# A change to a kernel

A Trainium2 kernel in Tile. Each change is traced through the code before it is run; then its result is given, and at the end why.

## The inputs

From the reference program:

~~~python
D_MODEL = 1024
BATCH = 1
SEQ = 1024
DEPTH = 1
CTX_LEN = 256
GRID_W = 64
D_F = D_MODEL // 2
N_FG = 4
FG = D_F // N_FG
D_M = D_MODEL // 2
N_H = 4
DH = D_M // N_H
CHUNK = 64
CONV_K = 3
N_GATE_KINDS = 4
FORGET_BIAS_LO = 3.0
FORGET_BIAS_HI = 6.0
N_BRANCH = 2
N_EXPERTS = 16
CAP_FACTOR = 2
D_FF_E = D_MODEL
EPS = 1e-6
OFF_F = 0
OFF_QK = OFF_F + D_F
OFF_V = OFF_QK + 2 * D_M
OFF_O = OFF_V + D_M
OFF_G = OFF_O + D_M
OFF_BR = OFF_G + N_GATE_KINDS * N_H
IN_COLS = OFF_BR + N_BRANCH * D_MODEL
kernel_name = 'hybrid_fourier_mlstm_ec_block'
_drawn_inputs = setup_inputs
def setup_inputs(seed: int = 0) -> dict:
    key = jax.random.key(seed)
    ks = jax.random.split(key, 20)
    nrm = jax.random.normal
    forget = jnp.linspace(FORGET_BIAS_LO, FORGET_BIAS_HI, N_H)
    zeros_h = jnp.zeros((N_H,))
    gate_base = jnp.stack([zeros_h, forget, zeros_h, forget])
    return {
        'x': nrm(ks[0], (BATCH, SEQ, D_MODEL), jnp.float32),
        'c': nrm(ks[1], (BATCH, D_MODEL), jnp.float32),
        'ctx': nrm(ks[2], (BATCH, CTX_LEN, D_MODEL), jnp.float32),
        'c_ctx': nrm(ks[3], (D_MODEL,), jnp.float32),
        'w_ada': nrm(ks[4], (DEPTH, D_MODEL, 6 * D_MODEL), jnp.float32) * (0.5 * D_MODEL ** -0.5),
        'b_ada': nrm(ks[5], (DEPTH, 6 * D_MODEL), jnp.float32) * 0.02,
        'g_norm1': 1.0 + 0.02 * nrm(ks[6], (DEPTH, D_MODEL), jnp.float32),
        'w_in': nrm(ks[7], (DEPTH, D_MODEL, IN_COLS), jnp.float32) * D_MODEL ** -0.5,
        'b_gates': gate_base[None] + 0.1 * nrm(ks[8], (DEPTH, N_GATE_KINDS, N_H), jnp.float32),
        'w_conv': nrm(ks[9], (DEPTH, CONV_K, CONV_K, 2 * D_M), jnp.float32) * (1.0 / CONV_K),
        'w_fourier': nrm(ks[10], (DEPTH, D_F, D_MODEL), jnp.float32) * D_F ** -0.5,
        'w_mlstm': nrm(ks[11], (DEPTH, D_M, D_MODEL), jnp.float32) * D_M ** -0.5,
        'w_out': nrm(ks[12], (DEPTH, D_MODEL, D_MODEL), jnp.float32) * D_MODEL ** -0.5,
        'g_norm2': 1.0 + 0.02 * nrm(ks[13], (DEPTH, D_MODEL), jnp.float32),
        'w_router': nrm(ks[14], (DEPTH, D_MODEL, N_EXPERTS), jnp.float32) * D_MODEL ** -0.5,
        'w_gate_e': nrm(ks[15], (DEPTH, N_EXPERTS, D_MODEL, D_FF_E), jnp.float32) * D_MODEL ** -0.5,
        'w_up_e': nrm(ks[16], (DEPTH, N_EXPERTS, D_MODEL, D_FF_E), jnp.float32) * D_MODEL ** -0.5,
        'w_down_e': nrm(ks[17], (DEPTH, N_EXPERTS, D_FF_E, D_MODEL), jnp.float32) * D_FF_E ** -0.5,
        'g_final': 1.0 + 0.02 * nrm(ks[18], (D_MODEL,), jnp.float32),
    }
def setup_inputs(seed=0):
    import zlib
    import numpy as np
    out = dict(_drawn_inputs(seed))
    spreads = {}
    factors = {'ctx': 7.632,
     'c_ctx': 6.975,
     'b_ada': 3.786,
     'g_norm1': 8.0,
     'g_norm2': 8.0,
     'g_final': 2.906}
    for name, (base, spread) in spreads.items():
        noise = np.random.default_rng([zlib.crc32(name.encode()), seed]).standard_normal(out[name].shape)
        drawn = base * np.exp(spread * noise) if base else spread * noise
        out[name] = __import__('jax').numpy.asarray(drawn.astype(out[name].dtype))
    for name, factor in factors.items():
        out[name] = (out[name] * factor).astype(out[name].dtype)
    return out
~~~

## The kernel

This version passes the check below. Parts that the changes do not touch are left out, as marked.

~~~python
import math
from contextlib import ExitStack
from functools import partial
import numpy as np
import concourse.bass as bass
import concourse.tile as tile
from concourse import mybir
from concourse._compat import with_exitstack
F32 = mybir.dt.float32
F32R = mybir.dt.float32r
BF16 = mybir.dt.bfloat16
I32 = mybir.dt.int32
AF = mybir.ActivationFunctionType
ALU = mybir.AluOpType
AX = mybir.AxisListType
PSUM = bass.MemoryType.PSUM
DRAM = bass.MemoryType.DRAM
D = 1024
T = 1024
TC = 256
NH = 4
DH = 128
NE = 16
CAP = 128
EPS = 1e-6
NEG = -1e30
KSCALE = float(np.float32(DH ** -0.5))
C_ID, C_SEL2, C_ONE, C_COS, C_SIN, C_MF, C_MB, C_TRI, C_IOTA, C_TOK, C_S16 = (
    0, 128, 130, 258, 386, 514, 642, 770, 898, 1026, 1042)
C_N = 1058
C_EARLY = 258
OFFP = 128.0
@with_exitstack
def hybrid_block(ctx: ExitStack, tc: tile.TileContext, I, out, taps=None):
# ... lines 35 to 37 left out
    class Engine:
        def __init__(self, eng):
            self.eng, self.last = eng, None
        def __getattr__(self, name):
            def call(*a, **k):
                r = getattr(self.eng, name)(*a, **k)
                if self in keep:
                    if self.last is not None:
                        after(r, self.last)
                    self.last = r
                return r
            return call
    def keep_order(*engines):
        keep[:] = engines
        for e in engines:
            e.last = None
    def after(a, b):
        tc.add_manual_dep(a.ins, b.ins.name,
                          mybir.DependencyInfo(mybir.DependencyClass.NoSync, mybir.DependencyReason.DATA),
                          reason="order")
    V, A, PE = Engine(nc.vector), Engine(nc.scalar), Engine(nc.tensor)
    SP, G = Engine(nc.sync), nc.gpsimd
    def tap(name, ap, idx=None):
        if name in taps:
            t = taps[name]
            SP.dma_start(t if idx is None else t[idx], ap)
    pool = lambda name, bufs, **kw: ctx.enter_context(tc.tile_pool(name=name, bufs=bufs, **kw))
    cp = pool("cp", 1)
# ... lines 66 to 71 left out
    def nm(s):
        n_uid[0] += 1
        return f"{s}_{n_uid[0]}"
    SLOTS = dict(X=(16, 4096), s4=(12, 4224), row=(6, 5120), pad=(2, 4752), wr=(2, 4224), wq=(2, 4224), wh=(3, 4096), wl=(2, 4096), wx=(1, 4096))
    def slot(tag):
        def get(shape, dt=F32, n=tag):
            return sp.tile(shape, dt, name=nm(n), tag=tag, bufs=SLOTS[tag][0])
        return get
    xs_, s4, row, padt, wr_, wq_, wh_, wl_, wx_ = (
        slot(t) for t in ("X", "s4", "row", "pad", "wr", "wq", "wh", "wl", "wx"))
    whi = lambda shape, dt=F32R: wh_(shape, dt)
    n_lo, n_wr = [0], [0]
    def wr(shape, dt=F32, n="wr"):
        n_wr[0] += 1
        return (wr_, wq_)[n_wr[0] % 2](shape, dt, n)
    def wlo(shape, dt=F32R):
        n_lo[0] += 1
        return (wl_, wl_, wx_)[n_lo[0] % 3](shape, dt)
    def mm(n="mm"):
        return pm.tile([128, 512], F32, name=nm(n), tag="mm", bufs=4)
    def ml(n="ml"):
        return pl.tile([128, 512], F32, name=nm(n), tag="ml", bufs=4)
    def small(shape, n, dt=F32, bufs=2):
        return sm.tile(shape, dt, name=nm(n), tag=n, bufs=bufs)
    def stg(shape, dt=F32):
        return sm.tile(shape, dt, name=nm("stg"), tag="stg", bufs=2)
    def split(hi, lo, src):
        a = A.copy(hi, src)
        return a, V.tensor_sub(lo, src, hi.bitcast(F32))
    def mm3(o, ah, al, bh, bl, start, stop):
        PE.matmul(o, ah, bh, start=start, stop=False)
        PE.matmul(o, ah, bl, start=False, stop=False)
        PE.matmul(o, al, bh, start=False, stop=stop)
    side = []
    def spawn(g, wait=0):
        side.append([g, wait])
    def tick(n=1):
        for _ in range(n):
            for e in list(side):
                if e[1] > 0:
                    e[1] -= 1
                elif next(e[0], "end") == "end":
                    side.remove(e)
    def drain(*names):
        while side:
            tick()
    cst = cp.tile([128, C_N], F32, name="cst")
    ccr = cp.tile([128, 8, 2], F32, name="ccr")
    SP.dma_start(ccr, I["cc"])
    vec = cp.tile([128, 16 + 8 + 72], F32, name="vec")
# ... lines 122 to 131 left out
    trib, oneb = cp.tile([128, 128], BF16, name="trib"), cp.tile([128, 128], BF16, name="oneb")
    G.memset(oneb, 1.0)
    eps = cp.tile([128, 1], F32, name="eps")
    V.memset(eps, EPS)
    cs = cp.tile([128, 8, 32], F32, name="cs")
    V.memset(cs, 0.0)
    A.activation(cs[:, :, 0:2], ccr, AF.Silu)
    def rms_cols(acc, rs):
        m = acc.shape[-1] // 128
        p = ml("ssq")
        for i in range(m):
            PE.matmul(p[:, i:i + 1], acc[:, 128 * i:128 * i + 128], ones[:, 0:1], start=True, stop=True)
        A.activation(rs[:, 0:m], p[:, 0:m], AF.Sqrt, bias=eps, scale=1.0 / D)
        V.reciprocal(rs[:, 0:m], rs[:, 0:m])
    def rms_rows(rs, m):
        p = ml("rb")
        for i in range(m):
            PE.matmul(p[:, 128 * i:128 * i + 128], rs[:, i:i + 1].to_broadcast([128, 128]), ident,
                      start=True, stop=True)
        return p[:, 0:128 * m]
    def keep_warm(n):
        p = ml("fill")
        for _ in range(n):
            PE.matmul(p, oneb, oneb[:, None, :].to_broadcast([128, 4, 128]), start=True, stop=True)
    shc = cp.tile([128, 8, 2, 2], F32, name="shc")
    gsc = cp.tile([128, 8, 2], F32, name="gsc")
    Hh, Hl = [], []
    WARM = [36, 6, 6, 6, 4]
    k0w = []
    def wk0(i):
        r = wr([128, 2, 384])
        SP.dma_start(r, I["wk0"][i])
        k0w.append(r)
    adaw = {}
    def ada1_load(dc):
        adaw[dc] = []
        for kh in range(2):
            r = xs_([128, 4, 256], n="ada")
            SP.dma_start(r, I["ada1"][dc, kh])
            adaw[dc] += [r[:, i, :] for i in range(4)]
    def ada1(dc, ks=range(8)):
        if 0 in ks:
            adap[dc] = ml("ada")
        for k in ks:
            j = k % 4
            PE.matmul(adap[dc][32 * j:32 * j + 32, 0:256], cs[:, k, :], adaw[dc][k], start=(k < 4), stop=(k >= 4),
                      tile_position=(0, 32 * j))
    def ada1_copy(dc):
        adar[dc] = stg([128, 256])
        A.copy(adar[dc], adap[dc][:, 0:256])
    def ada1_cols(dc):
        p, R = adap.pop(dc), adar.pop(dc)
        for kd in range(2):
            PE.matmul(p[:, 256 + 2 * kd:258 + 2 * kd], R[:, 128 * kd:128 * kd + 128], sel2, start=True, stop=True)
        b = bada.rearrange("p (a b) -> p a b", b=8)[:, :, dc:dc + 1]
        V.tensor_add(shc[:, dc], p[:, 256:260].rearrange("p (a b) -> p a b", b=2), b.to_broadcast([128, 2, 2]))
        V.tensor_scalar(gsc[:, dc, :], shc[:, dc, 1, :], 1.0, gn1[:, dc:dc + 1], op0=ALU.add, op1=ALU.mult)
    def h_mul(dc, s=slice(0, T), r=None):
        V.tensor_mul(xt[dc][:, s], xt[dc][:, s], rb[:, s] if r is None else r)
    def h_prep(dc, s=slice(0, T)):
        if dc == len(Hh):
            Hh.append(xs_([128, T], F32R, "Hh"))
            Hl.append(xs_([128, T], F32R, "Hl"))
        A.activation(xt[dc][:, s], xt[dc][:, s], AF.Identity, bias=shc[:, dc, 0, 0:1], scale=gsc[:, dc, 0:1])
        split(Hh[dc][:, s], Hl[dc][:, s], xt[dc][:, s])
        tap("hx", xt[dc][:, s], (dc, slice(0, 128), s))
    def k0_split(i):
        k0h[i], k0l[i] = whi([128, 2, 384]), wlo([128, 2, 384])
        split(k0h[i], k0l[i], k0w[i])
    def k0_part(dc, hs=(0, 1), pss=range(3)):
        uh, ul = k0h[dc // 2], k0l[dc // 2]
        kk = dc % 2
        for ps in pss:
            for (g, h), o in zip(g1, acc_k):
                if h in hs:
                    PE.matmul(o, (uh, ul, uh)[ps][:, kk, 128 * g:128 * g + 128],
                              (Hh, Hh, Hl)[ps][dc][:, 512 * h:512 * h + 512],
                              start=(dc == 0 and ps == 0), stop=(dc == 7 and ps == 2))
    g1 = [(g, h) for g in range(3) for h in range(2)]
    half = [slice(0, 512), slice(512, 1024)]
    adap, adar, k0h, k0l = {}, {}, {}, {}
    rs = [small([128, 4], "rs") for _ in range(2)]
    SP.dma_start(cst[:, 0:C_EARLY], I["cst"][:, 0:C_EARLY])
    xt = [s4([128, T], n="xt") for _ in range(8)]
    rb = row([128, T], n="rb")
    acc = row([128, T], n="acc")
    def x_load(h):
        for k in range(8):
            SP.dma_start(xt[k][:, half[h]], I["xT"][k][:, half[h]])
    x_load(0)
    ada1_load(0)
    wk0(0)
    ada1_load(1)
    x_load(1)
    ada1_load(2)
    wk0(1)
    ada1_load(3)
    keep_order(V, A, PE)
    sq = [{}, {}]
    def square(h, k):
        sq[h][k] = acc[:, half[h]] if k == 0 else (whi, stg)[k % 2]([128, 512], F32)
        A.activation(sq[h][k], xt[k][:, half[h]], AF.Square)
    def add(h, k):
        V.tensor_add(acc[:, half[h]], acc[:, half[h]], sq[h][k])
    square(0, 0)
    for k in range(1, 8):
        square(0, k)
        add(0, k)
    A.activation(rs[0][:, 0:1], eps, AF.Sqrt)
    keep_warm(WARM[0])
    ada1(0, range(4))
    rms_cols(acc[:, half[0]], rs[0])
    ada1(0, range(4, 8))
    ada1_load(4)
    ada1_copy(0)
    r = rms_rows(rs[0], 4)
    h_mul(0, half[0], r)
    ada1_cols(0)
    h_mul(1, half[0], r)
    h_mul(2, half[0], r)
    k0_split(0)
    for k in range(8):
        sq[1][k] = acc[:, half[1]] if k == 0 else (row if k < 5 else stg if k == 7 else whi)([128, 512], F32)
    sx = [xt[k][:, half[1]] for k in range(8)]
    def square(k):
        A.activation(sq[1][k], sx[k], AF.Square)
    def plus(e, a, b):
        e.tensor_add(sq[1][a], sq[1][a], sq[1][b])
    for k in range(3):
        G.tensor_mul(sq[1][k], sx[k], sx[k])
        if k:
            plus(G, 0, k)
    keep_warm(WARM[1])
    h_prep(0, half[0])
    A.copy(rb[:, half[0]], r)
    acc_k = [mm("k0") for _ in range(4)] + [ml("k0") for _ in range(2)]
    ada1(1, range(4))
    k0_part(0, (0,))
    ada1(1, range(4, 8))
    ada1_load(5)
    square(3)
    square(4)
    ada1_copy(1)
    keep_warm(WARM[2])
    V.tensor_mul(sq[1][5], sx[5], sx[5])
    ada1_cols(1)
    plus(V, 3, 4)
    plus(V, 3, 5)
    h_prep(1, half[0])
    square(6)
    square(7)
    plus(V, 0, 3)
    plus(V, 6, 7)
    plus(V, 0, 6)
    keep_warm(WARM[3])
    k0_part(1, (0,))
    ada1(2)
    ada1_load(6)
    k0h[1], k0l[1] = whi([128, 2, 384]), wlo([128, 2, 384])
    split(k0h[1], k0l[1], k0w[1])
    ada1_copy(2)
    rms_cols(acc[:, half[1]], rs[1])
    ada1_cols(2)
    r = rms_rows(rs[1], 4)
    h_mul(0, half[1], r)
    h_prep(2, half[0])
    h_mul(1, half[1], r)
    h_prep(0, half[1])
    keep_warm(WARM[4])
    k0_part(2, (0,))
    h_mul(2, half[1], r)
    h_prep(1, half[1])
    ada1(3)
    ada1_load(7)
    ada1_copy(3)
    k0_part(0, (1,))
    ada1_cols(3)
    h_prep(2, half[1])
    A.copy(rb[:, half[1]], r)
    k0_part(1, (1,))
    h_mul(3)
    ada1(4)
    ada1_copy(4)
    h_prep(3)
    k0_part(2, (1,))
    ada1_cols(4)
    h_mul(4)
    wk0(2)
    cxt = []
    Ch = [s4([128, 4, TC], F32R, "Ch") for _ in range(2)]
    Cl = [s4([128, 4, TC], F32R, "Cl") for _ in range(2)]
    accc = row([128, TC], n="accc")
    def ctx_load():
        for i in range(2):
            t = row([128, 4, TC], n="cxt")
            SP.dma_start(t, I["ctxT"][i])
            cxt.extend([t[:, j, :] for j in range(4)])
    def ctx_squares(ks):
        for k in ks:
            q = accc if k == 0 else padt([128, TC], n="sq")
            A.activation(q, cxt[k], AF.Square)
            if k:
                V.tensor_add(accc, accc, q)
    def ctx_h(k):
        V.tensor_mul(cxt[k], cxt[k], rbc)
        A.activation(cxt[k], cxt[k], AF.Identity, bias=shc[:, k, 0, 1:2], scale=gsc[:, k, 1:2])
        split(Ch[k // 4][:, k % 4, :], Cl[k // 4][:, k % 4, :], cxt[k])
    W = {}
    def fetch(name, src, shape):
        r = wr(shape)
        SP.dma_start(r, src)
        wh, wl = whi(shape), wlo(shape)
        split(wh, wl, r)
        W[name] = (wh, wl)
    for dc in range(3, 8):
        if dc == 3:
            ctx_load()
        if dc == 4:
            wk0(3)
        if dc == 5:
            SP.dma_start(cst[:, C_EARLY:C_N], I["cst"][:, C_EARLY:C_N])
        if dc + 2 < 8:
            ada1(dc + 2)
            ada1_copy(dc + 2)
        if dc + 2 < 8:
            h_mul(dc + 2)
        k0_part(dc, pss=range(1))
        if dc + 2 < 8:
            ada1_cols(dc + 2)
        if dc + 1 < 8:
            h_prep(dc + 1)
        if dc in (3, 5):
            k0_split(dc // 2 + 1)
        if 3 <= dc <= 6:
            ctx_squares(range(2 * dc - 6, 2 * dc - 4))
        k0_part(dc, pss=range(1, 3))
        if dc == 6:
            rms_cols(accc, rs[0])
            fetch(("w", 7), I["wt"][7], [128, 8, 128])
    rbc = row([128, TC], n="rbc")
    A.copy(rbc, rms_rows(rs[0], 2))
    keep_order()
    qkD = dr.tile([128, 8, 8, 128], F32, name="qkD")
    ktD = dr.tile([128, 10, 4, 128], F32, name="ktD")
    vD = [dr.tile([128, 516], F32, name=f"vD{t}") for t in range(10)]
    def k_tok(src, nt, t0, h):
        st = s4([128, nt, 128], n="ktok")
        for b in range(0, nt, 4):
            m = min(4, nt - b)
            p = ml("ktr")
            for j in range(m):
                PE.transpose(p[:, 128 * j:128 * j + 128], src[:, 128 * (b + j):128 * (b + j) + 128], ident)
            A.copy(st[:, b:b + m, :], p[:, :128 * m].rearrange("p (a b) -> p a b", b=128))
            yield
        SP.dma_start(ktD[:, t0:t0 + nt, h, :], st)
    def conv_x(ti, pad):
        ca = s4([128, 16, 64], n="ca")
        caf = ca.rearrange("p r c -> p (r c)")
        for j in range(9):
            src = pad[:, j // 3:j // 3 + 16, j % 3:j % 3 + 64]
            w = wcv[:, 9 * ti + j:9 * ti + j + 1]
            if j == 0:
                V.tensor_scalar(ca, src, w, None, op0=ALU.mult)
            else:
                V.scalar_tensor_tensor(ca, src, w, ca, op0=ALU.mult, op1=ALU.add)
            if j in (2, 5):
                yield
        A.activation(caf, caf, AF.Silu)
        SP.dma_start(qkD[:, :, ti, :], caf.rearrange("p (t j) -> p t j", j=128))
        tap("qk", caf, ti)
        if ti >= 4:
            spawn(k_tok(caf, 8, 2, ti - 4), 2)
        yield
    def conv_c(h, pad):
        ti = 4 + h
        ca = s4([128, 256], n="ca")
        V.tensor_scalar(ca, pad[:, 0:256], wcv[:, 9 * ti + 3:9 * ti + 4], None, op0=ALU.mult)
        for j in (1, 2):
            V.scalar_tensor_tensor(ca, pad[:, j:j + 256], wcv[:, 9 * ti + 3 + j:9 * ti + 4 + j], ca,
                                   op0=ALU.mult, op1=ALU.add)
        A.activation(ca, ca, AF.Silu)
        spawn(k_tok(ca, 2, 0, h), 2)
        yield
    convs = []
    def conv_run():
        while True:
            if convs:
                c = convs.pop(0)
                if c is None:
                    return
                yield from c
            else:
                yield
    def pad_x(get=padt):
        pad = get([128, 18, 66], n="pad")
        G.memset(pad, 0.0)
        return pad
    def pad_fill(pad, h, o):
        A.copy(pad[:, 1 + 8 * h:9 + 8 * h, 1:65], o.rearrange("p (r c) -> p r c", c=64))
    for g in range(3):
        pad = pad_x() if g < 2 else None
        if g < 2:
            for h in range(2):
                pad_fill(pad, h, acc_k[2 * g + h])
            convs.append(conv_x(4 + g, pad))
    spawn(conv_run())
    G.tensor_copy(trib, triS)
    def px_half(name, h, o):
        wh, wl = W[name]
        s = slice(512 * h, 512 * h + 512)
        for k in range(8):
            mm3(o, wh[:, k, :], wl[:, k, :], Hh[k][:, s], Hl[k][:, s], k == 0, k == 7)
    pad2 = pad_x(row)
    for h in range(2):
        pad_fill(pad2, h, acc_k[4 + h])
    convs.append(conv_x(6, pad2))
    padc = []
    def ctx_k(name, h):
        wh, wl = W[name]
        o = mm("pc")
        for k in range(8):
            mm3(o[:, :256], wh[:, k, :], wl[:, k, :], Ch[k // 4][:, k % 4, :], Cl[k // 4][:, k % 4, :],
                k == 0, k == 7)
        if h == 0:
            padc.append(row([128, 4, 258], n="padc"))
            G.memset(padc[0][:, :, 0:258:257], 0.0)
        A.copy(padc[0][:, h, 1:257], o[:, :256])
        convs.append(conv_c(h, padc[0][:, h, :]))
    def qk_tile(name, ti):
        pad = pad_x(row if ti == 7 else padt)
        for h in range(2):
            o = mm("px")
            px_half(name, h, o)
            pad_fill(pad, h, o)
            if h == 1:
                convs.append(conv_x(ti, pad))
            tick()
    vgh, vgl = {}, {}
    def vg_fetch(hf):
        for i in range(2):
            r = wr([128, 4, 264])
            SP.dma_start(r, I["wvg"][hf, i])
            get = (s4, row)[hf]
            vgh[hf, i], vgl[hf, i] = get([128, 4, 264], F32R, "vgh"), get([128, 4, 264], F32R, "vgl")
            c, d = split(vgh[hf, i].rearrange("p a b -> p (a b)"), vgl[hf, i].rearrange("p a b -> p (a b)"),
                         r.rearrange("p a b -> p (a b)"))
            if hf == 0:
                after(c, A.last)
                after(d, V.last)
# ... lines 481 to 495 left out
    def vg_tile(hf, t):
        o = mm("vg")
        for k in range(8):
            if t < 2:
                a, b = (z[k // 4][:, k % 4, 128 * t:128 * t + 128] for z in (Ch, Cl))
            else:
                a, b = (z[k][:, 128 * (t - 2):128 * (t - 2) + 128] for z in (Hh, Hl))
            mm3(o[:, :264], a, b, vgh[hf, k // 4][:, k % 4, :], vgl[hf, k // 4][:, k % 4, :], k == 0, k == 7)
        if len(vts) % 4 == 0:
# ... lines 505 to 507 left out
        vts.append(vt)
        A.copy(vt[:, :, 0:128], o[:, 0:256].rearrange("p (a b) -> p a b", b=128))
        A.copy(Gt[:, t, 8 * hf:8 * hf + 8], o[:, 256:264])
        SP.dma_start(vD[t][:, 258 * hf:258 * hf + 258], vt.rearrange("p a b -> p (a b)"))
    vs = []
# ... lines 513 to 520 left out
    for h in range(4):
        if h < 3:
            ctx_k(("c", h), h)
        else:
            ctx_k(("w", 7), 3)
        if h == 0:
# ... lines 527 to 545 left out
    rD = dr.tile([8, 8, 128], F32, name="rD")
    dD = dr.tile([8, 8, 128], F32, name="dD")
    def row_store(dst, d, src):
        SP.dma_start(dst[:, 4 * d:4 * d + 4, :].rearrange("t r j -> r t j"),
                     src[:, 256:1280].rearrange("r (t j) -> r t j", j=128))
    dnD = dr.tile([2, 4, 10], F32, name="dnD")
    def rows():
        V.tensor_add(Gt, Gt, bg[:, None, :].to_broadcast([128, 10, 16]))
        for d in range(2):
            A.activation(ls[:, :, d, :], g5[:, :, d, 1, :], AF.Abs)
        A.activation(ls, ls, AF.Exp, scale=-1.0)
        A.activation(ls, ls, AF.Ln, bias=1.0)
        G.memset(zc, 1.0)
        G.memset(zc[0:32, 0:1], 0.0)
        G.memset(zc[32:64, 127:128], 0.0)
        yield
        IR, FR = row([64, 1280], n="IR"), row([64, 1280], n="FR")
        for t0 in (0, 4, 8):
# ... lines 564 to 572 left out
            for j in range(m):
                PE.transpose(p[:, 128 * j:128 * j + 128], gp[:, j].rearrange("p a b c -> p (a b c)"), ident)
            A.copy(IR[:, 128 * t0:128 * (t0 + m)], p[0:64, :128 * m])
            A.copy(FR[:, 128 * t0:128 * (t0 + m)], p[64:128, :128 * m])
        yield
        cum, mr = row([64, 1280], n="cum"), row([64, 1280], n="mr")
        V.tensor_tensor_scan(mr[0:32, :], FR[0:32, :], IR[0:32, :], 0.0, op0=ALU.add, op1=ALU.max)
        V.tensor_tensor_scan(mr[32:64, 255::-1], FR[32:64, 255::-1], IR[32:64, 255::-1], 0.0,
                             op0=ALU.add, op1=ALU.max)
        V.tensor_tensor_scan(mr[32:64, 1279:255:-1], FR[32:64, 1279:255:-1], IR[32:64, 1279:255:-1],
                             mr[32:64, 0:1], op0=ALU.add, op1=ALU.max)
        yield
        for t in range(10):
            s = slice(128 * t, 128 * t + 128)
            V.tensor_tensor_scan(cum[0:32, s], zc[0:32, :], FR[0:32, s], 0.0, op0=ALU.mult, op1=ALU.add)
            sr = slice(128 * t + 127, 128 * t - 1 if t else None, -1)
            V.tensor_tensor_scan(cum[32:64, sr], zc[32:64, ::-1], FR[32:64, sr], 0.0, op0=ALU.mult, op1=ALU.add)
            if t == 4:
                yield
# ... lines 592 to 605 left out
        for d in range(2):
            row_store(rD, d, IR[32 * d:32 * d + 4])
        A.activation(RT2[0:64, :], mr, AF.Exp, scale=-1.0)
        V.tensor_add(dn, RE, M0)
        A.activation(dn, dn, AF.Exp)
# ... lines 611 to 623 left out
        for t in range(10):
            p = ml("ctr")
            for i, rt in enumerate((RT1, RT2)):
                PE.transpose(p[:, 128 * i:128 * i + 128], rt[:, 128 * t:128 * t + 128], ident)
            A.copy(col[:, t].rearrange("p a b c -> p (a b) c"),
                   p[:, 0:256].rearrange("p (a b) -> p a b", b=32)[:, :, 0:4])
            if t == 4:
                yield
    cD = [[dr.tile([128, 516], F32, name=f"cD{d}_{t}") for t in range(8)] for d in range(2)]
    order = (list(range(10)), [1, 0, 9, 8, 7, 6, 5, 4, 3, 2])
    def states():
        ld = {}
        def load(s):
            for d in range(2):
                t = order[d][s]
                kt = s4([128, 4, 128], n="kt")
                SP.dma_start(kt, ktD[:, t])
                vt = s4([128, 4, 129], n="vl")
                SP.dma_start(vt.rearrange("p a b -> p (a b)"), vD[t])
                ld[s, d] = (kt, vt)
# ... lines 644 to 646 left out
        for s in range(9):
            if s < 8:
                load(s + 1)
            for d in range(2):
# ... lines 651 to 654 left out
                for h in range(4):
                    G.tensor_scalar(kt[:, h, :], kt[:, h, :], wa[:, h:h + 1], KSCALE, op0=ALU.mult, op1=ALU.mult)
                for b in range(2):
                    p = ml("cu")
# ... lines 659 to 661 left out
                    if s == 0:
                        V.tensor_copy(cn[:, 2 * b:2 * b + 2, :], p[:, :258].rearrange("p (a b) -> p a b", b=129))
                    else:
                        for j in range(2):
                            h = 2 * b + j
                            V.scalar_tensor_tensor(cn[:, h, :], prev[d][:, h, :], dnb[:, d, h, t:t + 1],
                                                   p[:, 129 * j:129 * j + 129], op0=ALU.mult, op1=ALU.add)
                prev[d] = cn
                if s >= 1:
                    SP.dma_start(cD[d][order[d][s + 1] - 2], cn.rearrange("p a b -> p (a b)"))
            yield
    soD = dr.tile([128, 4, T], F32, name="soD")
    hmD = [dr.tile([128, 4, 512], F32, name=f"hmD{hf}") for hf in range(2)]
    mask = cst[:, C_MF:C_MF + 256].rearrange("p (d j) -> p d j", d=2)
    def chunk(t):
        tt = t + 2
        ts_ = slice(128 * t, 128 * t + 128)
        qk = s4([128, 8, 128], n="qk")
        SP.dma_start(qk, qkD[:, t])
# ... lines 681 to 694 left out
        for d in range(2):
            V.tensor_add(rbt[:, d], rbt[:, d], mask[:, d:d + 1, :].to_broadcast([128, 4, 128]))
            for h in range(4):
                A.activation(rbt[:, d, h, :], rbt[:, d, h, :], AF.Exp, bias=colA(tt, d)[:, h:h + 1])
            G.tensor_mul(qd[:, d], qd[:, d], qk[:, 0:4, :])
        yield
        for d in range(2):
            V.scalar_tensor_tensor(rbt[:, d], kq3, KSCALE, rbt[:, d], op0=ALU.mult, op1=ALU.mult)
        hs = row([128, 4, 128], n="hs")
        so = row([128, 4, 128], n="so")
        SP.dma_start(so, soD[:, :, ts_])
        yield
        for d in range(2):
# ... lines 708 to 717 left out
            for h in range(4):
                src = po[h // 2][:, 129 * (h % 2):129 * (h % 2) + 128]
                if d == 0:
                    A.activation(hs[:, h, :], src, AF.Copy, scale=ri[:, h:h + 1])
                else:
                    V.scalar_tensor_tensor(hs[:, h, :], src, ri[:, h:h + 1], hs[:, h, :], op0=ALU.mult, op1=ALU.add)
            yield
        tap("hm", hs.rearrange("p a b -> p (a b)"), t)
        p = ml("htr")
        for h in range(4):
# ... lines 728 to 730 left out
    def outputs():
        live = []
        for t in range(8):
            live.append(chunk(t))
            for _ in range(2):
                live = [g for g in live if next(g, "end") != "end"]
                yield
        while live:
            live = [g for g in live if next(g, "end") != "end"]
            yield
    def mlstm_fourier():
        yield from rows()
        yield
        yield from states()
        yield from outputs()
        yield from fourier()
    fuD = dr.tile([128, 4, 512], F32, name="fuD")
    uT = {}
    Fh0, Fl0 = [], []
    def fourier():
        tabh, tabl = [], []
        for ci in range(2):
            r = wr([128, 4, 258])
            SP.dma_start(r, I["tab"][ci])
            th, tl = row([128, 4, 258], F32R, "th"), row([128, 4, 258], F32R, "tl")
            split(th.rearrange("p a b -> p (a b)"), tl.rearrange("p a b -> p (a b)"),
                  r.rearrange("p a b -> p (a b)"))
            tabh.append(th)
            tabl.append(tl)
        yield
        for g in range(4):
# ... lines 762 to 772 left out
            spec = small([128, 2], "spec")
            A.copy(spec[:, 0:1], ps[:, 0:1])
            A.mul(spec[:, 1:2], ps[:, 0:1], -1.0)
            eh, el = s4([128, 2, 4, 128], F32R, "eh"), s4([128, 2, 4, 128], F32R, "el")
            for eo in range(2):
                pe_ = ml("eo")
                for q in range(4):
                    PE.matmul(pe_[:, 128 * q:128 * q + 128], ue[:, eo, q // 2, 128 * (q % 2):128 * (q % 2) + 128],
                              (cosC, sinC)[eo], start=True, stop=True)
                split(eh[:, eo].rearrange("p a b -> p (a b)"), el[:, eo].rearrange("p a b -> p (a b)"), pe_)
            yield
            pq = []
# ... lines 785 to 792 left out
            pe_, qe_ = stg([128, 258]), stg([128, 258])
            A.activation(pe_[:, 0:258:2], pq[0][:, 0:258:2], AF.Identity, bias=spec[:, 0:1])
            A.activation(pe_[:, 1:258:2], pq[0][:, 1:258:2], AF.Identity, bias=spec[:, 1:2])
            A.copy(qe_, pq[2][:, 0:258])
            ab = s4([128, 4, 258], n="ab")
            V.tensor_add(ab[:, 0], pe_, pq[1][:, 0:258])
# ... lines 799 to 807 left out
            SP.dma_start(fuD[:, g, :], fu[:, 512:1024])
            tap("fu", fu, g)
            if g % 2 == 0:
                Fh0.append(s4([128, 2, 512], F32R, "Fh"))
                Fl0.append(s4([128, 2, 512], F32R, "Fl"))
            split(Fh0[-1][:, g % 2, :], Fl0[-1][:, g % 2, :], fu[:, 0:512])
            yield
    arD = dr.tile([4, D], F32, name="arD")
    def ada_rows():
        for rd in range(2):
# ... lines 818 to 825 left out
            for k in range(8):
                for i in range(2):
                    r = wr([128, 2, 512])
                    SP.dma_start(r, I["ada2"][rd, k, i])
                    if k == 0:
                        V.tensor_scalar(sums[i], r, cs[:, k, 0:1], None, op0=ALU.mult)
                    else:
                        V.scalar_tensor_tensor(sums[i], r, cs[:, k, 0:1], sums[i], op0=ALU.mult, op1=ALU.add)
                yield
            p = ml("ada")
# ... lines 836 to 840 left out
            if rd == 1:
                V.scalar_tensor_tensor(ar[0:64, :], ar[0:64, :], 1.0, gn2, op0=ALU.add, op1=ALU.mult)
            SP.dma_start(arD[2 * rd:2 * rd + 2].rearrange("a (h c) -> (a h) c", c=512), ar[0:128:32, :])
    def bc(i, get=s4):
        t = get([128, D], n="bc")
        SP.dma_start(t, arD[i].partition_broadcast(128))
        return t
    sgD = [[dr.tile([128, 2, 512], F32, name=f"sgD{d}_{h}") for h in range(2)] for d in range(8)]
    def o_tile(name, i):
        so = s4([128, T], n="so")
        for h in range(2):
            o = mm("px")
            px_half(name, h, o)
            A.activation(so[:, 512 * h:512 * h + 512], o, AF.Sigmoid)
            tick()
        SP.dma_start(soD[:, i, :], so)
    def br_tile(name, i):
        for h in range(2):
            o = mm("px")
            px_half(name, h, o)
            sg = stg([128, 512])
            A.activation(sg, o, AF.Sigmoid)
            SP.dma_start(sgD[i % 8][h][:, i // 8, :], sg)
            tick()
    def u_tile(name, g):
        uT[g] = s4([128, T], n="uT")
        for h in range(2):
            o = mm("px")
            px_half(name, h, o)
            A.copy(uT[g][:, 512 * h:512 * h + 512], o)
            tick()
# ... lines 872 to 886 left out
    def m_half(hf, Mh, Ml):
        for i in range(2):
            r = wr([128, 2, 512])
            SP.dma_start(r, hmD[hf][:, 2 * i:2 * i + 2, :])
            Mh.append(s4([128, 2, 512], F32R, "Mh"))
            Ml.append(s4([128, 2, 512], F32R, "Ml"))
            last_m = split(Mh[-1], Ml[-1], r)[0]
        return last_m
    def f_half(hf, Fh, Fl):
        for i in range(2):
            r = wr([128, 2, 512])
            SP.dma_start(r, fuD[:, 2 * i:2 * i + 2, :])
            Fh.append(s4([128, 2, 512], F32R, "Fh"))
            Fl.append(s4([128, 2, 512], F32R, "Fl"))
            split(Fh[-1], Fl[-1], r)
# ... lines 902 to 906 left out
        def load(k):
            if k < 8:
                r[k] = s4([128, D])
                SP.dma_start(r[k], I["wo"][k])
# ... lines 911 to 925 left out
    wrt = cp.tile([128, 8, 32], F32, name="wrt")
    G.memset(wrt, 0.0)
    SP.dma_start(wrt[:, :, 0:NE], I["wrt"])
    accD = dr.tile([T, D], F32, name="accD")
    hxD = dr.tile([T, D], F32, name="hxD")
    aff = cp.tile([128, 8, NE], F32, name="aff")
# ... lines 932 to 934 left out
    c16 = cp.tile([128, NE], F32, name="c16")
# ... lines 936 to 941 left out
    V.tensor_mul(wrt, wrt, g2c[:, :, None].to_broadcast([128, 8, 32]))
    def x1_turn(x1, hT, b, copy=None):
        p = ml("x1t")
        for j in range(4):
            PE.transpose(p[:, 128 * j:128 * j + 128], x1[:, 128 * (4 * b + j):128 * (4 * b + j) + 128], ident)
        (copy or A.copy)(hT[:, 4 * b:4 * b + 4, :], p.rearrange("p (a b) -> p a b", b=128))
    def router(ps, hT, ks):
        for k in ks:
            j = k % 4
            PE.matmul(ps[32 * j:32 * j + 32, 0:128], wrt[:, k, :], hT[:, k, :], start=(k < 4), stop=(k >= 4),
                      tile_position=(0, 32 * j))
    def softmax(t, ps, rstd, mid=lambda: None, copy=None):
        lc = small([128, 128], "lc", bufs=1)
        (copy or A.copy)(lc, ps[:, 0:128])
# ... lines 956 to 959 left out
        A.activation(lt, lt, AF.Exp, bias=mx[:, 0:1], accum_out=mx[:, 1:2])
# ... lines 961 to 966 left out
        hx = wlo([128, D], F32)
# ... lines 968 to 974 left out
        def store():
            SP.dma_start(hxD[128 * t:128 * t + 128, :], hx)
            SP.dma_start(accD[128 * t:128 * t + 128, :], x1)
            tap("x1", x1, t)
# ... lines 979 to 984 left out
        A.activation(xr, x1, AF.Square, accum_out=st[:, 0:1])
# ... lines 986 to 997 left out
    def half_sort(t0, reg):
        S, wk = srt[0:64, 384 * reg:384 * reg + 64], srt[0:64, 384 * reg + 64:384 * reg + 128]
        M = [srt[0:32, 384 * reg + 128 + 128 * i:384 * reg + 256 + 128 * i] for i in range(2)]
# ... lines 1001 to 1023 left out
    def bitonic(M, a, d):
        while d:
            i4, o4 = (m.rearrange("p (b c d) -> p b c d", c=2, d=d) for m in (M[a], M[1 - a]))
            V.tensor_max(o4[:, :, 0, :], i4[:, :, 0, :], i4[:, :, 1, :])
            V.tensor_tensor(o4[:, :, 1, :], i4[:, :, 0, :], i4[:, :, 1, :], op=ALU.min)
            a = 1 - a
            d //= 2
            yield 3
        return a
# ... lines 1033 to 1049 left out
    def steps(g, n):
        k = 0
        for _ in g:
            k += 1
            if k % n == 0:
                yield
    def pair_sort(t0):
        yield from steps(half_sort(t0, 0), 8)
        yield
        if t0:
            yield from steps(take_in(t0, 0), 8)
        yield
        yield from steps(take_in(t0, 1, first=(t0 == 0)), 8)
    def y_fetch(d):
        fetch(("y", d), I["wfm"][d], [128, 8, 128])
    def wo_half(t4, nh, at):
        o = mm("wo")
        s = slice(t4 % 2 * 128, t4 % 2 * 128 + 128)
        for k in range(8):
            h, l = mg[k // 4, t4 // 2]
            mm3(o, h[:, k % 4, s], l[:, k % 4, s], wo[k, nh][:, 0, :], wo[k, nh][:, 1, :], k == 0, k == 7)
            at(k)
        return o
    RUN = [0, 0, 0, 0, 0, 6, 5, 5]
    KEEP = (V, A, PE)
    LOADS = [8, 0, 0, 4, 0, 0, 8, 5, 4]
# ... lines 1076 to 1134 left out
    AHEAD = 3
# ... lines 1136 to 1148 left out
    def load():
# ... lines 1150 to 1157 left out
        if gathered:
            tc.add_manual_dep(dma.ins, gathered.pop().ins.name,
# ... lines 1160 to 1162 left out
    def loads(n):
        for _ in range(n):
            load()
    def prepare(shared=False):
# ... lines 1167 to 1170 left out
        if shared:
            last["V"] = V.tensor_sub(wl[:, 0:512], raw[:, 0:512], wh[:, 0:512].bitcast(F32))
            g = G.tensor_sub(wl[:, 512:1024], raw[:, 512:1024], wh[:, 512:1024].bitcast(F32))
            tc.add_manual_dep(g.ins, last["V"].ins.name,
# ... lines 1175 to 1177 left out
            last["V"] = V.tensor_sub(wl, raw, wh.bitcast(F32))
# ... lines 1179 to 1204 left out
    def early(t):
        x1, st = x1s[t], sts[t]
        hTs[t] = wr_([128, 8, 128])
        if t < 7:
            A.activation(st[:, 2:3], eps, AF.Sqrt)
        x1_turn(x1, hTs[t], 0)
        A.activation(xrs[t][:, 0:512], x1[:, 0:512], AF.Square, accum_out=st[:, 0:1])
        V.tensor_scalar(st[:, 1:2], st[:, 0:1], 1.0 / D, EPS, op0=ALU.mult, op1=ALU.add)
    def late(t, copy=None):
        x1, st = x1s[t], sts[t]
        A.activation(xrs[t][:, 512:1024], x1[:, 512:1024], AF.Square, accum_out=st[:, 2:3])
        A.activation(st[:, 2:3], st[:, 2:3], AF.Sqrt, bias=st[:, 1:2], scale=1.0 / D)
        x1_turn(x1, hTs[t], 1, copy)
        V.reciprocal(st[:, 3:4], st[:, 2:3])
        A.activation(st[:, 2:3], eps, AF.Exp)
    def listed(t0, reg):
        yield from half_sort(t0, reg)
        yield from take_in(t0, 0)
        yield from take_in(t0, 1)
    def x1_half(t, nh, o):
        n = slice(512 * nh, 512 * nh + 512)
        V.tensor_mul(x1s[t][:, n], o, ga1b[:, n])
        V.tensor_add(x1s[t][:, n], x1s[t][:, n], xrs[t][:, n])
    def do_router(t):
        pss[t] = ml("lg")
        router(pss[t], hTs[t], range(8))
    def do_list(t0):
        bg.append(listed(t0, 1))
# ... lines 1233 to 1239 left out
    def x_fetch(t):
        xrs[t] = wq_([128, D])
        SP.dma_start(xrs[t], I["xr"][t])
# ... lines 1243 to 1247 left out
        def at(k):
            run(RUN[i])
            if k in hooks[i]:
                hooks[i][k]()
# ... lines 1252 to 1283 left out
    for _ in take_in(6, 0):
        pass
    for _ in take_in(6, 1, last=True):
        pass
    m1 = srt[0:16, 128:129]
    V.tensor_reduce(m1, top[top_at[0]], axis=AX.X, op=ALU.min)
# ... lines 1290 to 1305 left out
    pos = cp.tile([128, NE, 8], BF16, name="pos")
    pe2 = srt[:, 384:640].rearrange("p (a t e) -> p a t e", a=2, t=8)
    def ranks(s):
        V.scalar_tensor_tensor(pe2[:, :, :, s], pr4[:, :, :, s], -OFFP, ge[:, :, :, s], op0=ALU.add, op1=ALU.mult)
        V.tensor_add(pos[:, s, :].rearrange("p e t -> p t e"), pe2[:, 0, :, s], pe2[:, 1, :, s])
# ... lines 1311 to 1321 left out
    def one_hot(e):
        oneh[e] = stg([128, 128, 8], BF16)
        V.tensor_tensor(oneh[e].rearrange("p j (a b) -> p j a b", b=2),
                        iot2[:, :, None, :].to_broadcast([128, 128, 4, 2]),
                        pos[:, e:e + 1, :].rearrange("p o (a b) -> p o a b", b=2).to_broadcast([128, 128, 4, 2]),
                        op=ALU.is_equal)
    def choose(e):
        p = ml("sel")
        for t in range(8):
            PE.matmul(p[:, 0:5], oneh[e][:, :, t], ta[:, t, e, :], start=(t == 0), stop=(t == 7))
        ix[e] = small([128, 1], "ix", I32, bufs=4)
        vl[e] = small([128, 1], "vl", F32, bufs=4)
        V.tensor_scalar(ix[e], p[:, 0:1], p[:, 1:2], None, op0=ALU.add)
        V.tensor_reduce(vl[e], p[:, 2:5], axis=AX.X, op=ALU.add)
        xsr[e] = wr_([128, D], n="xsr")
        return G.indirect_dma_start(out=xsr[e], out_offset=None, in_=hxD,
                                    in_offset=bass.IndirectOffsetOnAxis(ap=ix[e][:, :1], axis=0))
    def turn(e):
        xs[e] = transp(xsr[e], row)
    def transp(src, get):
        r = []
        for b in range(2):
            p = ml("tr")
            for j in range(4):
                PE.transpose(p[:, 128 * j:128 * j + 128], src[:, 128 * (4 * b + j):128 * (4 * b + j) + 128], ident)
            r.append(get([128, 2, 4, 128], F32R, "tr"))
            split(r[b][:, 0], r[b][:, 1], p.rearrange("p (a b) -> p a b", b=128))
        return r
# ... lines 1350 to 1366 left out
    SHARED = ((0, 3), (2, 7), (1, 4), (1, 7))
    sg_, hid = {}, {}
    def gate(e, hooks):
        o = product(e, 0, xs[e], hooks)
        sg_[e] = s4([128, D], n="sg")
        for n in range(2):
            after(A.activation(sg_[e][:, 512 * n:512 * n + 512], o[n], AF.Silu), last["A"])
    def up(e, hooks):
        o = product(e, 1, xs[e], hooks)
        for n in range(2):
            s = slice(512 * n, 512 * n + 512)
            after(V.tensor_mul(sg_[e][:, s], sg_[e][:, s], o[n]), last["V"])
    def hidden(e):
        hid[e] = transp(sg_[e], padt)
# ... lines 1381 to 1391 left out
        G.indirect_dma_start(out=accD, out_offset=bass.IndirectOffsetOnAxis(ap=ix[e][:, :1], axis=0),
                             in_=y, in_offset=None, compute_op=ALU.add)
# ... lines 1394 to 1397 left out
    for _ in range(4):
# ... lines 1399 to 1402 left out
    def row_fetch(src):
        r = stg([128, 512])
        for h in range(2):
            SP.dma_start(r[32 * h:32 * h + 1, :], src[512 * h:512 * h + 512].unsqueeze(0))
        return r
    def row_spread(r):
        b = s4([128, D], n="bc")
        for h in range(2):
            q = slice(32 * h, 32 * h + 1)
            p = ml("bc")
            PE.matmul(p, ones[q, :], r[q, :], start=True, stop=True, tile_position=(32 * h, 0))
            A.copy(b[:, 512 * h:512 * h + 512], p)
        return b
# ... lines 1416 to 1446 left out
    G.indirect_dma_start(out=ar, out_offset=None, in_=accD,
                         in_offset=bass.IndirectOffsetOnAxis(ap=ix[e][:, :1], axis=0))
    def norm(o, a):
        st = small([128, 4], "sf", bufs=9)
        A.activation(o, a, AF.Square, accum_out=st[:, 0:1])
        A.activation(st[:, 1:2], st[:, 0:1], AF.Sqrt, bias=eps, scale=1.0 / D)
        V.reciprocal(st[:, 2:3], st[:, 1:2])
        return V.scalar_tensor_tensor(o, a, st[:, 2:3], gfb, op0=ALU.mult, op1=ALU.mult)
    stores = []
    def finish(t0, t1):
        for t in range(t0, t1):
            o = row([128, D], n="fo")
            last["fo"] = norm(o, fin[t])
            stores.append(SP.dma_start(out[128 * t:128 * t + 128, :], o))
# ... lines 1461 to 1467 left out
    for d in stores:
        tc.add_manual_dep(last_rows.ins, d.ins.name,
# ... lines 1470 to 1534 left out
def kernel(**inputs):
    import concourse.bacc as _bacc
    from concourse.bass_utils import run_bass_kernel_spmd as _run
    arrays = {f"in_{k}_dram": v for k, v in _layout(inputs).items()}
    nc = _bacc.Bacc("TRN2", target_bir_lowering=False, num_devices=1)
    I = {k[3:-5]: nc.dram_tensor(k, v.shape, mybir.dt.from_np(v.dtype), kind="ExternalInput").ap()
         for k, v in arrays.items()}
    out = nc.dram_tensor("out_0_dram", (T, D), F32, kind="ExternalOutput").ap()
    with tile.TileContext(nc) as tc:
        hybrid_block(tc, I, out)
    r = _run(nc, [arrays], core_ids=[0])
    return r.results[0]["out_0_dram"].reshape(1, T, D)
~~~

## The check

Each version is built for the chip and then run in the instruction-level simulator with its race detector on. The run must end, and the outputs must be finite and agree with the reference within bounds. A version can fail by a data race, a semaphore race, a deadlock, NaN or inf, wrong values, a read of memory that it has not written, or a refusal by the build. The simulator fills memory that was never written with NaN and refuses most reads of bytes that still belong to an earlier tile. Tile gives a tile its slot at its first write; tiles of one tag take their slots in the order in which the code first writes them, while other ready work may be reordered; a deadlock over slots is found when the kernel is built.

## Change 1, to the kernel above

~~~diff
--- before.py
+++ after.py
@@ -187,14 +187,16 @@
         V.tensor_add(shc[:, dc], p[:, 256:260].rearrange("p (a b) -> p a b", b=2), b.to_broadcast([128, 2, 2]))
         V.tensor_scalar(gsc[:, dc, :], shc[:, dc, 1, :], 1.0, gn1[:, dc:dc + 1], op0=ALU.add, op1=ALU.mult)
     def h_mul(dc, s=slice(0, T), r=None):
-        V.tensor_mul(xt[dc][:, s], xt[dc][:, s], rb[:, s] if r is None else r)
+        V.scalar_tensor_tensor(xt[dc][:, s], xt[dc][:, s], gsc[:, dc, 0:1], rb[:, s] if r is None else r,
+                               op0=ALU.mult, op1=ALU.mult)
     def h_prep(dc, s=slice(0, T)):
         if dc == len(Hh):
             Hh.append(xs_([128, T], F32R, "Hh"))
             Hl.append(xs_([128, T], F32R, "Hl"))
-        A.activation(xt[dc][:, s], xt[dc][:, s], AF.Identity, bias=shc[:, dc, 0, 0:1], scale=gsc[:, dc, 0:1])
-        split(Hh[dc][:, s], Hl[dc][:, s], xt[dc][:, s])
-        tap("hx", xt[dc][:, s], (dc, slice(0, 128), s))
+        sh = shc[:, dc, 0, 0:1]
+        A.activation(Hh[dc][:, s], xt[dc][:, s], AF.Identity, bias=sh)
+        V.scalar_tensor_tensor(Hl[dc][:, s], xt[dc][:, s], sh, Hh[dc][:, s].bitcast(F32),
+                               op0=ALU.add, op1=ALU.subtract)
     def k0_split(i):
         k0h[i], k0l[i] = whi([128, 2, 384]), wlo([128, 2, 384])
         split(k0h[i], k0l[i], k0w[i])
@@ -222,9 +224,9 @@
     ada1_load(0)
     wk0(0)
     ada1_load(1)
-    x_load(1)
     ada1_load(2)
     wk0(1)
+    x_load(1)
     ada1_load(3)
     keep_order(V, A, PE)
     sq = [{}, {}]
@@ -245,67 +247,59 @@
     ada1_load(4)
     ada1_copy(0)
     r = rms_rows(rs[0], 4)
+    ada1_cols(0)
     h_mul(0, half[0], r)
-    ada1_cols(0)
-    h_mul(1, half[0], r)
-    h_mul(2, half[0], r)
     k0_split(0)
+    A.copy(rb[:, half[0]], r)
+    keep_warm(WARM[1])
+    ada1(1)
+    ada1_copy(1)
+    h_prep(0, half[0])
+    acc_k = [mm("k0") for _ in range(4)] + [ml("k0") for _ in range(2)]
+    ada1_cols(1)
+    h_mul(1, half[0])
+    k0_part(0, (0,))
+    ada1(2)
+    ada1_load(5)
+    h_prep(1, half[0])
+    ada1_copy(2)
+    k0h[1], k0l[1] = whi([128, 2, 384]), wlo([128, 2, 384])
+    split(k0h[1], k0l[1], k0w[1])
+    ada1_cols(2)
+    h_mul(2, half[0])
+    k0_part(1, (0,))
+    h_prep(2, half[0])
     for k in range(8):
         sq[1][k] = acc[:, half[1]] if k == 0 else (row if k < 5 else stg if k == 7 else whi)([128, 512], F32)
     sx = [xt[k][:, half[1]] for k in range(8)]
     def square(k):
         A.activation(sq[1][k], sx[k], AF.Square)
-    def plus(e, a, b):
-        e.tensor_add(sq[1][a], sq[1][a], sq[1][b])
-    for k in range(3):
-        G.tensor_mul(sq[1][k], sx[k], sx[k])
-        if k:
-            plus(G, 0, k)
-    keep_warm(WARM[1])
-    h_prep(0, half[0])
-    A.copy(rb[:, half[0]], r)
-    acc_k = [mm("k0") for _ in range(4)] + [ml("k0") for _ in range(2)]
-    ada1(1, range(4))
-    k0_part(0, (0,))
-    ada1(1, range(4, 8))
-    ada1_load(5)
-    square(3)
-    square(4)
-    ada1_copy(1)
-    keep_warm(WARM[2])
-    V.tensor_mul(sq[1][5], sx[5], sx[5])
-    ada1_cols(1)
-    plus(V, 3, 4)
-    plus(V, 3, 5)
-    h_prep(1, half[0])
-    square(6)
-    square(7)
-    plus(V, 0, 3)
-    plus(V, 6, 7)
-    plus(V, 0, 6)
+    def plus(a, b):
+        V.tensor_add(sq[1][a], sq[1][a], sq[1][b])
+    square(0)
+    square(1)
+    plus(0, 1)
+    for k in range(2, 8):
+        if k == 5:
+            V.tensor_mul(sq[1][5], sx[5], sx[5])
+        else:
+            square(k)
+        plus(0, k)
+    k0_part(2, (0,))
+    ada1(3)
+    ada1_load(6)
+    ada1_copy(3)
+    rms_cols(acc[:, half[1]], rs[1])
+    ada1_cols(3)
     keep_warm(WARM[3])
-    k0_part(1, (0,))
-    ada1(2)
-    ada1_load(6)
-    k0h[1], k0l[1] = whi([128, 2, 384]), wlo([128, 2, 384])
-    split(k0h[1], k0l[1], k0w[1])
-    ada1_copy(2)
-    rms_cols(acc[:, half[1]], rs[1])
-    ada1_cols(2)
     r = rms_rows(rs[1], 4)
     h_mul(0, half[1], r)
-    h_prep(2, half[0])
+    h_prep(0, half[1])
     h_mul(1, half[1], r)
-    h_prep(0, half[1])
-    keep_warm(WARM[4])
-    k0_part(2, (0,))
     h_mul(2, half[1], r)
     h_prep(1, half[1])
-    ada1(3)
     ada1_load(7)
-    ada1_copy(3)
     k0_part(0, (1,))
-    ada1_cols(3)
     h_prep(2, half[1])
     A.copy(rb[:, half[1]], r)
     k0_part(1, (1,))
~~~

### Trace

1. The diff, hunk by hunk.
 - Hunk 1a: `h_mul` becomes a `V.scalar_tensor_tensor` that also multiplies by `gsc[:, dc, 0:1]`. It touches `xt`, `rb` or the PSUM row `r`, and newly reads `gsc`.
 - Hunk 1b: `h_prep` writes `Hh` straight from an Identity activation with bias `sh`. It forms `Hl` as `(xt + sh) - Hh` on V, and the `tap` is gone.
 - Hunk 2: `x_load(1)` moves behind `ada1_load(2)` and `wk0(1)` on the SP queue.
 - Hunk 3: the prologue for chunks 0 to 2 is reordered. It touches, among others, tags `ml`, `mm`, `stg`, `wh`, `wx`, `row` and `X`. The GpSimd squares go, `plus` loses its engine argument, `rb[:, half[0]]` is copied earlier, and `ada1(3)`, its copy and its columns move before the half-1 statistics.
 - The loop `for dc in range(3, 8)` lies after the last hunk and is unchanged.

2. Arithmetic of hunk 1. Before, h = (x·rb)·gsc + sh. After, `h_mul` gives x·gsc·rb and `h_prep` adds sh, which is the same value. `Hh` is the rounded F32R result and `Hl` is the remainder. `ctx_h` works on `cxt` with its own scale and bias and does not call `h_mul`, so nothing there is scaled twice. The values are right provided `gsc[:, dc]` exists when `h_mul(dc)` runs.

3. Operand legality. In `h_mul`, in0 is SBUF, the scalar is a [128,1] SBUF column, and in1 is SBUF `rb` or PSUM `r`. The Trainium skill's PSUM page allows a VectorE instruction at most one tensor input from PSUM; here there is one. In `h_prep` all inputs are SBUF and start at partition 0. These forms are legal.

4. Are the half-1 squares taken from raw x? `square(k)` reads `sx[k] = xt[k][:, half[1]]`. The `h_mul` calls before it are `h_mul(0, half[0], r)`, `h_mul(1, half[0])` and `h_mul(2, half[0])`, which cover columns 0 to 511. The first half-1 write is `h_mul(0, half[1], r)`, after `rms_cols(acc[:, half[1]], rs[1])`. The squares see raw x.

5. Is `rb` written before its reads? `h_mul(1, half[0])` now passes no `r`, so it reads `rb[:, half[0]]`. `A.copy(rb[:, half[0]], r)` is printed earlier, and Tile orders that read after the write. `rb[:, half[1]]` is copied before `h_mul(3)`. This holds.

6. Slots of `ml` (4).
 - First writes run fill, ada0, ssq, rb0, fill, ada1, two `k0` accumulators, ada2, ada3, ssq1, fill, rb1, ada4.
 - At `k0_part(0, (0,))`, ada1 is live, and ada0, ssq, rb0 and the fill have all had their last use printed earlier. Two of those slots serve the accumulators.
 - At ssq1 the live set is two accumulators, ada3 and ssq1, which is 4.
 - `ada1_cols(3)` then frees ada3 for the fill, and rb1 takes the slot of ssq1 or of the fill.
 - Each need is met by a release earlier in the printed order. No cycle appears.

7. Slots of the SBUF tags.
 - `X` (16): `ada1_load` 0 to 4 take 10, Hh0/Hl0 bring 12, load 5 brings 14, Hh1/Hl1 bring 16. Hh2/Hl2 need two, and chunk 0's pair was last read in `ada1(0, range(4, 8))`. Load 6 uses chunk 1's pair, load 7 chunk 2's.
 - `wh` (3): `k0h[0]`, `k0h[1]`, then `sq[1][5]`. `sq[1][6]` waits for `plus(0, 5)`, which precedes `square(6)`.
 - `stg` (2): adar0, adar1, adar2, `sq[1][7]`, adar3, each pair-wise predecessor consumed earlier.
 - `row` (6): `rb`, `acc` and `sq[1][1..4]` are exactly 6. `cxt` and `accc` come after the sums.
 - Nothing here waits on a later release.

8. Removed blocks. The GpSimd squares carried only their own dependencies on `sx` and `sq`. Their replacement on A and V is tracked by tile. The move of `x_load(1)` on SP only delays data whose readers wait for it.

9. Is `gsc[:, dc]` written before each `h_mul(dc)`? The only printed writer is `ada1_cols`: `V.tensor_scalar(gsc[:, dc, :], ...)`. The tile is `gsc = cp.tile([128, 8, 2], F32, name="gsc")`, and no printed line clears it.
 - dc = 0: `ada1_cols(0)` now precedes `h_mul(0, half[0], r)`. The hunk swapped them for this reason.
 - dc = 1 and 2: `ada1_cols(1)` and `ada1_cols(2)` precede their `h_mul`.
 - dc = 3: `ada1_cols(3)` comes before the half-1 rows, `h_mul(3)` after.
 - dc = 4: `ada1_cols(4)` then `h_mul(4)`, as printed.
 - dc = 5, first loop trip (`dc == 3`): `ada1(5)`, `ada1_copy(5)`, then `h_mul(5)`, then `k0_part(3, pss=range(1))`, and only then `ada1_cols(5)`.

10. Could that inversion be harmless? Before the change `h_mul` read only `xt` and `rb`, so the loop order was sound. Now `h_mul(5)` reads `gsc[:, 5, 0:1]`, element 10 of 16 per partition. Writes up to then have covered chunks 0 to 4, elements 0 to 9. Tile takes dependencies in traced order, so the later write in `ada1_cols(5)` becomes a write after that read. V is also held in code order by `keep_order(V, A, PE)`. The scheduler therefore cannot move the write ahead.

11. Middle and last trips. At `dc == 4`, `h_mul(6)` precedes `ada1_cols(6)`. At `dc == 5`, `h_mul(7)` precedes `ada1_cols(7)`. Chunks 5, 6 and 7 all read their scale before it is written, over all 1024 columns.

12. What the read returns. The `gsc` tile has its slot from the write for chunk 0, so the bytes belong to it, but elements 10, 12 and 14 have had no write. The simulator holds NaN there. `xt[5]` would become NaN, then `Hh[5]` and `Hl[5]`, then every `k0` accumulator.

13. Weighing. Slots, PSUM use, legality and arithmetic close. One fault stands, certain on every schedule: from the first trip of the loop, `h_mul(dc + 2)` reads a column of `gsc` that `ada1_cols(dc + 2)` writes only afterwards. The first thing met should be the read of never-written memory. NaN in `xt[5]` is its consequence, and might be the form in which it is reported. The forecast is a failure by that read.

Verdict before the run: it reads memory that it has not written, or goes out of bounds (chance of passing: 3 in 100).

### Result

The version read memory that it had not written, or went out of bounds.

~~~text
RuntimeError: Attempt to read data for sbuf tensor gsc_86 (id: 14) accessed memory that's uninitialized
~~~

## Trying a fix

Steps 9 to 12 found this fault. The tensor `gsc_86` in the message is the tile `gsc`: in the loop, `h_mul(dc + 2)` reads `gsc[:, dc, 0:1]` ahead of its writer, `ada1_cols(dc + 2)`, first for chunk 5, then for 6 and 7.

~~~diff
--- before.py
+++ after.py
@@ -348,9 +348,8 @@
             ada1(dc + 2)
             ada1_copy(dc + 2)
-        if dc + 2 < 8:
-            h_mul(dc + 2)
         k0_part(dc, pss=range(1))
         if dc + 2 < 8:
             ada1_cols(dc + 2)
+            h_mul(dc + 2)
         if dc + 1 < 8:
             h_prep(dc + 1)
~~~

Each `gsc` column is now written by `ada1_cols(dc + 2)` before `h_mul(dc + 2)` reads it, and `h_prep` of that chunk still comes a trip later. The patch adds no tile and leaves the PE order alone, so the slot counts of `ml`, `stg` and `X` stay as traced. The remaining risk is a second fault in the reordered prologue, hidden until now: a slot cycle would already have stopped the build, which leaves values, and the algebra holds. Chance of passing: 92 in 100.

The patched version passed the check.

The run confirms that the patched version passes; it was not run on a chip. The patch cures the fault and keeps all of change 1. It gives up an overlap: `h_mul(dc + 2)` now waits for `ada1_cols(dc + 2)`, whose matmuls stand behind `k0_part(dc, pss=range(1))` in PE order. Moving `ada1_cols(dc + 2)` above that call, behind `ada1_copy(dc + 2)`, is another place to mend. No run tested the prologue hunks alone.

## Why change 1 failed

The rule comes from the check and the code: a read takes what earlier code wrote, and a write issued later cannot supply it. Before the change the loop had the same order, but the scale was read only in `h_prep(dc + 1)`, one trip after its `ada1_cols`. A chip would be harmed too: by the code, chunks 5 to 7 would be scaled by leftover SBUF bytes (not run).

The trace in hindsight. The forecast was right. Steps 9 to 12 decided it: the inverted pair in the loop, the three chunks affected, and element 10 all recount correctly.

Step 6 is false in several places. "At `k0_part(0, (0,))`, ada1 is live": `ada1_cols(1)`, the last user of that tile, is printed before that call. "the live set is two accumulators, ada3 and ssq1, which is 4": `k0_part` with `hs` of `(0,)` writes only accumulators 0, 2 and 4. The second `ml` accumulator, index 5, is first written in `k0_part(0, (1,))`, after rb1. The set at ssq1 is therefore 3, and the first-write list places that accumulator too early. The conclusion of no cycle is not harmed.

Step 1 has a smaller slip: it says that the columns of `ada1(3)` move before the half-1 statistics. `ada1(3)` and its copy do, but `ada1_cols(3)` is printed after `rms_cols(acc[:, half[1]], rs[1])`, and only before the `rms_rows` call. Steps 6 and 9 place it rightly.

The failing run got past the build, so it had neither a slot cycle nor a refusal by the build; on the values it says nothing. The patched version keeps those hunks and passed, so none of them hid a second fault that the check finds.

To carry over. When a factor is moved from a later helper into an earlier one, check at every call site, including loops outside the diff, that the factor's writer comes before the earlier helper.
